# A change to a kernel

A Trainium2 kernel in raw Bass for eight cores. Each change is traced through the code before it is run; then its result is given, and at the end why.

## The inputs

From the reference program:

~~~python
D_MODEL = 2048
BATCH = 8
SEQ = 2048
DEPTH = 1
CHUNK = 64
SUB_CHUNK = 16
N_SUB = CHUNK // SUB_CHUNK
A_HEADS = 8
A_HEAD_DIM = 128
A_WIDTH = A_HEADS * A_HEAD_DIM
B_HEADS = 4
B_KEY_DIM = 128
B_VAL_DIM = 256
B_KEY_WIDTH = B_HEADS * B_KEY_DIM
B_VAL_WIDTH = B_HEADS * B_VAL_DIM
GK_RANK = 16
GATE_LOGIT_NORMALIZER = 16.0
IN_WIDTH = 4 * A_WIDTH + 2 * B_KEY_WIDTH + 2 * B_VAL_WIDTH + GK_RANK + 2 * D_MODEL
FFN_HIDDEN = -(-(8 * D_MODEL) // (3 * 256)) * 256
N_MOD = 6
EPS = 1e-6
kernel_name = "hgrn2_gla_parallel_hybrid_adaln"
def setup_inputs(seed: int = 0) -> dict:
    key = jax.random.key(seed)
    ks = jax.random.split(key, 20)
    D, L = D_MODEL, DEPTH
    def nrm(k, shape, s):
        return jax.random.normal(k, shape, jnp.float32) * s
    return {
        "x": nrm(ks[0], (BATCH, SEQ, D), 1.0),
        "c": nrm(ks[1], (BATCH, D), 1.0),
        "w_ada": nrm(ks[2], (L, D, N_MOD * D), 0.5 * D ** -0.5),
        "b_ada": nrm(ks[3], (L, N_MOD * D), 0.01),
        "norm1_w": 1.0 + nrm(ks[4], (L, D), 0.02),
        "w_in": nrm(ks[5], (L, D, IN_WIDTH), D ** -0.5),
        "w_gk2": nrm(ks[6], (L, GK_RANK, B_KEY_WIDTH), GK_RANK ** -0.5),
        "b_gk2": nrm(ks[7], (L, B_KEY_WIDTH), 0.01),
        "lb_param": nrm(ks[8], (L + 1, A_WIDTH), 0.5),
        "a_norm_w": 1.0 + nrm(ks[9], (L, A_HEAD_DIM), 0.02),
        "b_norm_w": 1.0 + nrm(ks[10], (L, B_VAL_DIM), 0.02),
        "w_up_a": nrm(ks[11], (L, A_WIDTH, D), A_WIDTH ** -0.5),
        "w_up_b": nrm(ks[12], (L, B_VAL_WIDTH, D), B_VAL_WIDTH ** -0.5),
        "w_o": nrm(ks[13], (L, D, D), D ** -0.5),
        "norm2_w": 1.0 + nrm(ks[14], (L, D), 0.02),
        "w_ffn_in": nrm(ks[15], (L, D, 2 * FFN_HIDDEN), D ** -0.5),
        "w_ffn_out": nrm(ks[16], (L, FFN_HIDDEN, D), FFN_HIDDEN ** -0.5),
        "final_norm_w": 1.0 + nrm(ks[17], (D,), 0.02),
    }
~~~

## The kernel

This version passes the check below. Parts that the changes do not touch are left out, as marked.

~~~python
import numpy as np
import concourse.bass as bass
import concourse.mybir as mybir
from concourse.bass_utils import run_bass_kernel_spmd
from contextlib import ExitStack
F32 = mybir.dt.float32
BF16 = mybir.dt.bfloat16
AF = mybir.ActivationFunctionType
ALU = mybir.AluOpType
D = 2048
T = 2048
ST = 1024
NST = T // ST
EPS = 1e-6
UNIT = 512
KB = 1024
NSLOT = 6
GK = 4
MPLAIN = 2
SM_BADA = 0
SM_N1 = 96
SM_N2 = 112
SM_NF = 128
SM_LB0 = 144
SM_LB1 = 152
SM_ANW = 160
SM_BNW = 161
SM_BGK = 163
SM_C = 167
SM_LO = 183
NSM = 184
TABLE = {AF.Tanh: 'S', AF.Silu: 'S', AF.Ln: 'L', AF.Exp: 'L'}
class Tl:
    def __init__(self, base, name, off, ncols, dtype, parts=128, p0=0, keys=None, gran=0):
        self.base, self.name, self.off, self.ncols, self.dtype = base, name, off, ncols, dtype
        self.parts, self.p0, self.fixed, self.gran = parts, p0, keys, gran
        self.esz = 2 if dtype == BF16 else 4
        size = ncols * self.esz
        if name == 'PS':
            ap = base[p0:p0 + parts, :]
            if dtype == BF16:
                ap = ap.bitcast(BF16)
            self.ap = ap[:, off // self.esz:off // self.esz + ncols]
            self.keys = keys
            return
        ap = base[p0:p0 + parts, off // 4:(off + size + 3) // 4]
        if dtype == BF16:
            ap = ap.bitcast(BF16)
        self.ap = ap
        unit = gran or UNIT
        self.keys = keys or tuple((name, unit, u) for u in range(off // unit, (off + size - 1) // unit + 1))
    def cols(self, lo, hi, p0=None, parts=None):
        return Tl(self.base, self.name, self.off + lo * self.esz, hi - lo, self.dtype,
                  self.parts if parts is None else parts, self.p0 if p0 is None else p0, self.fixed, self.gran)
class Key:
    def __init__(self, ap, keys):
        self.ap, self.keys = ap, keys
# ... lines 58 to 60 left out
LAT = {'pe': 0.21, 'act': 0.12, 'dve': 0.10, 'pool': 0.15}
class Graph:
    def __init__(self, nc, es):
        self.nc, self.es = nc, es
        self.eng = {'pe': nc.tensor, 'act': nc.scalar, 'dve': nc.vector, 'pool': nc.gpsimd, 'sp': nc.sync}
        self.ops = []
        self.lastw = {}
        self.readers = {}
        self.K = 0.0
        self.nsem = 0
    def newsem(self, name):
        self.nsem += 1
        return self.es.enter_context(self.nc.semaphore(f"{name}_{self.nsem}"))
    def op(self, eng, fns, reads=(), writes=(), cost=0.2, key=0.0, dsem=None, nbytes=0, table=None, after=(), lag=0.0):
        o = Op()
        o.lag = lag
        o.idx = len(self.ops)
        o.eng, o.cost, o.dsem, o.nbytes, o.table = eng, cost, dsem, nbytes, table
        o.fns = fns if isinstance(fns, (list, tuple)) else [fns]
        o.key = self.K + key + 1e-6 * o.idx
        preds = {}
        for t in reads:
            for k in t.keys:
                w = self.lastw.get(k)
                if w is not None:
                    preds[w] = 2
                if k[0] == 'PS':
                    for r in self.readers.get(k, ()):
                        if self.ops[r].eng != eng:
                            preds.setdefault(r, 1)
        for t in writes:
            for k in t.keys:
                w = self.lastw.get(k)
                if w is not None:
                    preds.setdefault(w, 1)
                for r in self.readers.get(k, ()):
                    preds.setdefault(r, 1)
        for a in after:
            preds.setdefault(a.idx, 1)
        preds.pop(o.idx, None)
        for t in reads:
            for k in t.keys:
                self.readers.setdefault(k, []).append(o.idx)
        for t in writes:
            for k in t.keys:
                self.lastw[k] = o.idx
                self.readers[k] = []
        o.preds = preds
        self.ops.append(o)
        return o
# ... lines 111 to 216 left out
def build_nc(trace=None):
    nc = bass.Bass("TRN2", target_bir_lowering=False)
    def din(name, shape):
        return nc.dram_tensor(name, list(shape), F32, kind="ExternalInput").ap()
# ... lines 221 to 227 left out
    w_ada_d = din("w_ada_l", [64, 128, 2048])
    w_in_d = din("w_in_l", [56, 128, 2048])
# ... lines 230 to 237 left out
    outT = nc.dram_tensor("outT", [16, 128, T], F32, kind="ExternalOutput").ap()
    with ExitStack() as es:
        g = Graph(nc, es)
        SBb = es.enter_context(nc.sbuf_tensor("SB", [128, 207 * KB // 4], F32))
        PSb = [es.enter_context(nc.psum_tensor(f"PS{i}", [128, 512], F32)) for i in range(8)]
        def sb(off, n, dt, parts=128):
            return Tl(SBb, 'SB', off, n, dt, parts)
        def bank(i, dt=F32):
            return Tl(PSb[i], 'PS', 0, 512 if dt == F32 else 1024, dt, keys=(('PS', i),))
        o = 0
        def const(n, dt, gran=0):
            nonlocal o
            t = Tl(SBb, 'SB', o, n, dt, gran=gran)
            if gran:
                t = Tl(SBb, 'SB', o, n, dt, keys=None, gran=gran)
            o += (n * t.esz + 63) // 64 * 64
            return t
# ... lines 255 to 279 left out
        WOF = 16 * KB
        HT = 44 * KB
        MG = 76 * KB
        Y = 108 * KB
        Z = 140 * KB
        def ring(off, n, cols, dt):
            esz = 2 if dt == BF16 else 4
            tiles = [sb(off + i * cols * esz, cols, dt) for i in range(n)]
            st = [0]
            def nxt():
                st[0] += 1
                return tiles[(st[0] - 1) % n]
            return nxt
        hT = [sb(HT + 2 * KB * k, 1024, BF16) for k in range(16)]
# ... lines 294 to 321 left out
        def dbank():
            dpos[0] += 1
            return dring[(dpos[0] - 1) % len(dring)]
        def sbank():
            spos[0] += 1
            return 4 + (spos[0] - 1) % 4
        wsem = [g.newsem("w") for _ in range(NSLOT)]
        wpos = [0]
        def isap(x):
            return isinstance(x, Tl)
        def act(out, in_, func, bias=None, scale=None, key=0.0):
            kw = {}
            if bias is not None:
                kw['bias'] = bias.ap if isap(bias) else bias
            if scale is not None:
                kw['scale'] = scale.ap if isap(scale) else scale
            aps = [x for x in (bias, scale) if isap(x)]
            n = in_.ncols
            cost = 0.19 + n * 0.000833 + 0.09 * len(aps)
            return g.op('act', lambda e: e.activation(out=out.ap, in_=in_.ap, func=func, **kw), reads=[in_] + aps,
                 writes=[out], cost=cost, key=key, table=TABLE.get(func))
        def tt(out, in0, in1, op, key=0.0, in1ap=None, outap=None, in0ap=None):
            return g.op('dve', lambda e: e.tensor_tensor(out=outap if outap is not None else out.ap,
                                                  in0=in0ap if in0ap is not None else in0.ap,
                                                  in1=in1ap if in1ap is not None else in1.ap, op=op),
                 reads=[in0, in1], writes=[out], cost=0.155 + in0.ncols * 0.00104, key=key)
        def padd(out, in0, in1, key=0.0):
            g.op('pool', lambda e: e.tensor_tensor(out=out.ap, in0=in0.ap, in1=in1.ap, op=ALU.add),
                 reads=[in0, in1], writes=[out], cost=0.3 + in0.ncols * 0.0027, key=key)
        def ts(out, in0, s1, s2, op0, op1, key=0.0):
            aps = [x for x in (s1, s2) if isap(x)]
            v1 = s1.ap if isap(s1) else s1
            v2 = s2.ap if isap(s2) else s2
            g.op('dve', lambda e: e.tensor_scalar(out=out.ap, in0=in0.ap, scalar1=v1, scalar2=v2, op0=op0, op1=op1),
                 reads=[in0] + aps, writes=[out], cost=0.16 + in0.ncols * 0.00052 + 0.05 * len(aps), key=key)
        def stt(out, in0, s, in1, op0, op1, key=0.0, accum=None):
            aps = [s] if isap(s) else []
            v = s.ap if isap(s) else s
            kw = {'accum_out': accum.ap} if accum is not None else {}
            return g.op('dve', lambda e: e.scalar_tensor_tensor(out=out.ap, in0=in0.ap, scalar=v, in1=in1.ap, op0=op0, op1=op1, **kw),
                 reads=[in0, in1] + aps, writes=[out] + ([accum] if accum is not None else []),
                 cost=0.2 + in0.ncols * 0.00104 + (0.1 if accum is not None else 0), key=key)
        def copy(out, in_, key=0.0, eng='dve', outap=None, inap=None, n=None):
            n = in_.ncols if n is None else n
            if eng == 'dve':
                f = 0.00052 if in_.name == 'SB' else 0.00104
                g.op('dve', lambda e: e.tensor_copy(out=outap if outap is not None else out.ap,
                                                    in_=inap if inap is not None else in_.ap),
                     reads=[in_], writes=[out], cost=0.155 + n * f, key=key)
            else:
                act(out, in_, AF.Copy, key=key)
        def dma(q, out, in_, sem, reads=(), writes=(), nbytes=0, key=0.0, after=(), lag=0.0):
            oa = out.ap if hasattr(out, 'keys') else out
            ia = in_.ap if hasattr(in_, 'keys') else in_
            return g.op(q, lambda e: e.dma_start(out=oa, in_=ia), reads=list(reads), writes=list(writes), dsem=sem,
                        nbytes=nbytes, cost=0.6, key=key, after=after, lag=lag)
        def memset(t, v):
            g.op('dve', lambda e: e.memset(t.ap, v), writes=[t], cost=0.1 + t.ncols * 0.001)
        def mm(fns, reads, writes, cost, key=0.0):
            g.op('pe', fns, reads=reads, writes=writes, cost=cost, key=key)
        hold = []
        def wload(src, ncols, key=0.0, after=(), lag=0.0):
            i = wpos[0] % NSLOT
            wpos[0] += 1
            t = sb(WOF + i * 4096, ncols, BF16)
            full = sb(WOF + i * 4096, 2048, BF16)
            dma('pool', t, src, wsem[i], writes=[full], nbytes=128 * ncols * 4, key=key - 20.0, after=list(after) + hold, lag=lag)
            return t
        def wpair(t, src, sem, key=0.0):
            dma('pool', t, src, sem, writes=[t], nbytes=512 * t.ncols, key=key - 20.0)
            return t
        def wload2(src, key=0.0, ncols=4096):
            wpos[0] += wpos[0] % 2
            i = wpos[0] % NSLOT
            wpos[0] += 2
            return wpair(sb(WOF + i * 4096, ncols, BF16), src, wsem[i], key)
        def H(t, hf):
            if isinstance(hf, tuple):
                return t.cols(hf[0], hf[0] + hf[1])
            return t.cols(hf * 512, hf * 512 + 512)
        def width(hf):
            return hf[1] if isinstance(hf, tuple) else 512
        def dense_half(w, acts, hf, evac, gk=GK):
            nk = len(acts)
            n = width(hf)
            p = bank(dbank()).cols(0, n)
            for k0 in range(0, nk, gk):
                ks = range(k0, min(nk, k0 + gk))
                fns = [(lambda e, k=k: e.matmul(p.ap, w.ap[:, k * 128:(k + 1) * 128], H(acts[k], hf).ap,
                                                start=(k == 0), stop=(k == nk - 1))) for k in ks]
                mm(fns, [w] + [H(acts[k], hf) for k in ks], [p], 0.000421 * n * len(ks))
                g.K += 0.000421 * n * len(ks)
            evac(hf, p)
        def product(p, w, acts, first, again=False):
            nk = len(acts)
            for k0 in range(0, nk, GK):
                ks = range(k0, min(nk, k0 + GK))
                fns = [(lambda e, k=k: e.matmul(p.ap, w.ap[:, k * 128:(k + 1) * 128], acts[k].ap,
                                                start=(first and k == 0), stop=(k == nk - 1),
                                                skip_group_check=again)) for k in ks]
                mm(fns, [w] + [acts[k] for k in ks], [p], 0.2154 * len(ks))
                g.K += 0.2154 * len(ks)
        def vtt(out, in0, in1, op, reads, writes, n, key=0.0):
            g.op('dve', lambda e: e.tensor_tensor(out=out, in0=in0, in1=in1, op=op), reads=reads, writes=writes,
                 cost=0.16 + n * 0.00052, key=key)
# ... lines 427 to 463 left out
        def rr(t, c):
            return t.ap.rearrange("p (n t) -> p n t", t=c)
# ... lines 466 to 480 left out
            def again():
                for i in range(hk):
                    mid = ev[i].cols(512, 1536)
                    s_ = sums[i].ap.rearrange("p (n c) -> p n c", n=1).broadcast_to([128, 2, 512])
                    vtt(rr(both[i], 512), rr(mid, 512), s_, ALU.add, [mid, sums[i]], [both[i]], 1024, key=-8.0)
            return bs, make, again
        def tt16(out, in0, in1, op, n):
            vtt(out.ap, in0.ap, in1.ap, op, [in0, in1], [out], n, key=-10.0)
        def dense(src, acts, evac, gk=GK, w=None):
            w = w or wload(src, len(acts) * 128)
            for hf in range(2):
                dense_half(w, acts, hf, evac, gk)
# ... lines 493 to 497 left out
        usem = [g.newsem("u") for _ in range(4)]
# ... lines 499 to 513 left out
        for t_ in persA + persB:
            memset(t_, 0.0)
        for t_, c_ in ((cm64, 64), (cm128, 128)):
            memset(t_, 1.0)
            g.op('dve', lambda e, t_=t_, c_=c_: e.memset(t_.ap.rearrange("p (n c) -> p n c", c=c_)[:, :, 0:1], 0.0),
                 writes=[t_], cost=0.1)
        def sm(c0, n=1):
            return smalls.cols(c0, c0 + n)
        tt(lbt, sm(SM_LB0, 8), sm(SM_LB1, 8), ALU.subtract)
        act(lbt, lbt, AF.Tanh, scale=0.5)
        ts(alpha, lbt, 0.25, 0.75, ALU.mult, ALU.add)
# ... lines 525 to 527 left out
        ts(bsc1, sm(SM_BADA + 16, 16), 1.0, None, ALU.add, ALU.bypass)
        def col(t, i):
            return t.cols(i, i + 1)
        def ada_chunk(m, w, key):
            stt(w, w, 1.0, cond, ALU.mult, ALU.mult, accum=col(modr, m), key=key)
        def norm_finish(acc, rs, hf):
            accs = acc if isinstance(acc, list) else [acc]
            p = bank(sbank()).cols(0, width(hf))
            mm([lambda e, n=n, a=a: e.matmul(p.ap, onesD.ap, H(a, hf).ap, start=(n == 0), stop=(n == len(accs) - 1))
                for n, a in enumerate(accs)], [onesD] + [H(a, hf) for a in accs], [p], 0.0018 * width(hf) * len(accs))
            act(H(rs, hf), p, AF.Ln, bias=EPS)
            act(H(rs, hf), H(rs, hf), AF.Exp, scale=-0.5)
        def phaseA_first():
            adar = ring(172 * KB, 8, 2048, BF16)
            asem = [g.newsem("a") for _ in range(8)]
            xall = [sb(Y + 4 * KB * k, 1024, F32) for k in range(16)]
            rs = sb(MG, 1024, F32)
            r_q = ring(MG + 4 * KB, 4, 1024, F32)
            nb = [bank(0), bank(1)]
            xl = [dma('sp', xall[k], xT[k, :, 0:ST], xsem[k], writes=[xall[k]], nbytes=1 << 19, key=-500) for k in range(16)]
            for k in range(16):
                q = r_q()
                act(q, xall[k], AF.Square, key=-300)
                for hf in range(2):
                    mm([lambda e, k=k, hf=hf, q=q: e.matmul(nb[hf].ap, onesD.ap, H(q, hf).ap, start=(k == 0), stop=(k == 15))],
                       [onesD, H(q, hf)], [nb[hf]], 0.87, key=-300)
            for hf in range(2):
                act(H(rs, hf), nb[hf], AF.Ln, bias=EPS, key=-300)
                act(H(rs, hf), H(rs, hf), AF.Exp, scale=-0.5, key=-300)
            ccol = sb(MG + 20 * KB, 16, BF16)
            act(ccol, sm(SM_C, 16), AF.Silu, key=-800)
            ws = []
            banks = [[bank(2 * j + hf) for hf in range(2)] for j in range(3)]
            hts = []
            gate = {1: 8, 2: 11}
            for kc in range(16):
                for i in range(2):
                    m = 16 * (1 - i) + kc
                    n = 2 * kc + i
                    w = adar()
                    dma('pool', w, w_adc_d[m], asem[n % 8], writes=[w], nbytes=1 << 20, key=-400 + n,
                        after=[xl[gate.get(n, 13)]] if 0 < n < 8 else ())
                    if n % 2 and n < 6:
                        ws.append(wload(w_in_d[(8, 0, 24)[n // 2]], 2048, key=-380 + n + 0.5, after=[xl[13]]))
                    p = bank(6 + i)
                    mm([lambda e, p=p, w=w, k=k: e.matmul(p.ap[:, 0:1], w.ap[:, k * 128:(k + 1) * 128], ccol.ap[:, k:k + 1],
                                                          start=(k == 0), stop=(k == 15)) for k in range(16)],
                       [w, ccol], [p], 1.0, key=-400)
                    if i == 0:
                        ts(col(a1, kc), p.cols(0, 1), col(bsc1, kc), sm(SM_N1 + kc), ALU.add, ALU.mult, key=-400)
                    else:
                        tt(col(mod, m), p.cols(0, 1), sm(SM_BADA + m), ALU.add, key=-400)
                for hf in range(2):
                    x = H(xall[kc], hf)
                    tt(x, x, H(rs, hf), ALU.mult, key=-350)
                for hf in range(2):
                    hts.append(act(H(hT[kc], hf), H(xall[kc], hf), AF.Identity, bias=col(mod, kc), scale=col(a1, kc), key=-350))
            for kc in range(16):
                for j in range(3):
                    for hf in range(2):
                        p = banks[j][hf]
                        mm([lambda e, p=p, j=j, hf=hf, kc=kc: e.matmul(p.ap, ws[j].ap[:, kc * 128:(kc + 1) * 128],
                                                                       H(hT[kc], hf).ap, start=(kc == 0), stop=(kc == 15))],
                           [ws[j], H(hT[kc], hf)], [p], 0.2154, key=-100)
            return banks, hts
        def next_squares(s, step):
            k, c = step // 4, step % 4
            x = sb((206, 15)[c % 2] * KB, 256, F32)
            rs = sb(40 * KB, 1024, F32)
            acc = rs.cols(c * 256, c * 256 + 256)
            dma('sp', x, xT[k, :, s * ST + c * 256:s * ST + c * 256 + 256], nsem[c % 2], writes=[x], nbytes=1 << 17, lag=4.0)
            if k:
                act(x, x, AF.Square, key=8)
                tt(acc, acc, x, ALU.add, key=8)
            else:
                act(acc, x, AF.Square, key=8)
            if k == 15 and c % 2:
                norm_finish(rs, rs, c // 2)
        def next_hidden(s, k):
            rs = sb(40 * KB, 1024, F32)
            n = k % 5
            x = sb((188 + 4 * n) * KB if n < 2 else MG + 4 * n * KB, 1024, F32)
            dma('sp', x, xT[k, :, s * ST:s * ST + ST], psem[1 + n], writes=[x], nbytes=1 << 19)
            for hf in range(2):
                tt(H(x, hf), H(x, hf), H(rs, hf), ALU.mult, key=8)
            for hf in range(2):
                act(H(hT[k], hf), H(x, hf), AF.Identity, bias=col(mod, k), scale=col(a1, k), key=8)
        class Hd:
            pass
        def scan(dst, src, mask):
            g.op('dve', lambda e: e.tensor_tensor_scan(out=dst.ap, data0=mask.ap, data1=src.ap, initial=0.0,
                                                       op0=ALU.mult, op1=ALU.add),
                 reads=[mask, src], writes=[dst], cost=1.22)
        def kdec(h, hf, eb, C):
            n = 512 // C
            b0, b1 = H(h.B0, hf), H(h.B1, hf)
            tt(b1, b0, eb, ALU.mult, outap=rr(b1, C), in0ap=rr(b0, C),
               in1ap=rr(eb, C)[:, :, C - 1:C].broadcast_to([128, n, C]))
            e_ = h.ebl.cols(hf * n, hf * n + n)
            copy(e_, eb, outap=e_.ap.rearrange("p (n o) -> p n o", o=1), inap=rr(eb, C)[:, :, C - 1:C], n=n)
        hcount = [0]
        def newhead(ne):
            h = Hd()
            h.B0, h.B1, h.B2, h.B5 = r_B0(), r_B1(), r_B2(), r_B5()
            h.B4 = [r_B4() for _ in range(ne)]
            h.ebl = ebl_t[hcount[0] % 3]
            hcount[0] += 1
            return h
        def vgroup(gi):
            ws = [wload(w_v_d[gi * 4 + i], 2048) for i in range(4)]
            vt = r_v[gi % 2]
            for tb in range(8):
                p = bank(dbank())
                for i in range(4):
                    fns = [(lambda e, i=i, j=j, p=p, tb=tb: e.matmul(p.ap, hT[4 * i + j].ap[:, tb * 128:(tb + 1) * 128],
                                                         ws[i].ap[:, j * 512:(j + 1) * 512],
                                                         start=(i == 0 and j == 0), stop=(i == 3 and j == 3)))
                           for j in range(4)]
                    mm(fns, [ws[i]] + [hT[4 * i + j].cols(tb * 128, tb * 128 + 128) for j in range(4)], [p], 0.2154 * 4)
                    g.K += 0.2154 * 4
                copy(vt.cols(tb * 512, tb * 512 + 512), p)
            return vt
        def frontA(i, h, pre={}):
            ebs = {}
            def ev_f(hf, p):
                th, b, eb, enb = r_th(), r_b(), r_eb(), r_enb()
                act(th, p, AF.Tanh, scale=0.5)
                act(b, th, AF.Ln, bias=col(alpha, i), scale=col(beta, i))
                scan(b, b, cm64)
                act(eb, b, AF.Exp)
                act(enb, b, AF.Exp, scale=-1.0)
                stt(H(h.B0, hf), th, 1.0, enb, ALU.subtract, ALU.mult)
                kdec(h, hf, eb, 64)
                ebs[hf] = eb
            def ev_q(hf, p):
                q = r_sq()
                act(q, p, AF.Silu)
                stt(H(h.B2, hf), q, col(nbeta, i), ebs[hf], ALU.mult, ALU.mult)
            def ev_g(hf, p):
                act(H(h.B4[0], hf), p, AF.Silu)
            for n_, c_, ev in (('f', 8 + i, ev_f), ('q', i, ev_q), ('g', 24 + i, ev_g)):
                if n_ in pre:
                    for hf in range(2):
                        ev(hf, pre[n_][hf])
                else:
                    dense(w_in_d[c_], hT, ev)
        def gk_low(after):
            dma('sp', wgk2, wgk2_d[:, :], csem[7], writes=[wgk2], nbytes=1 << 18, key=-30, after=after)
            dma('pool', wgkl, wgkl_d[:, :], csem[8], writes=[wgkl], nbytes=1 << 18, key=-30, after=after)
            copy(wg_hi, wgk2)
            tt(wg_lo, wgk2, wg_hi, ALU.subtract)
            for hf in range(2):
                p = bank(dbank())
                fns = [(lambda e, k=k, p=p, hf=hf: e.matmul(p.ap[32 * (k % 4):32 * (k % 4) + 32, :], wgkl.ap[:, k * 32:(k + 1) * 32],
                                                H(hT[k], hf).ap, start=(k < 4), stop=(k >= 12),
                                                tile_position=(0, 32 * (k % 4)))) for k in range(16)]
                mm(fns, [wgkl] + [H(t, hf) for t in hT], [p], 1.0)
                copy(gkh, p)
                stt(gkl[hf], gkh, sm(SM_LO), p, ALU.mult, ALU.add)
        def frontB(i, h):
            ebs, enbs = {}, {}
            for hf in range(2):
                p = bank(dbank())
                mm([lambda e, p=p, hf=hf, w_=w_, n_=n_: e.matmul(p.ap, w_.ap[:, i * 128:(i + 1) * 128], gkl[hf].ap,
                                                                 start=(n_ == 0), stop=(n_ == 1))
                    for n_, w_ in enumerate((wg_hi, wg_lo))], [wg_hi, wg_lo, gkl[hf]], [p], 0.43)
                b, eb, enb = r_b(), r_eb(), r_enb()
                act(b, p, AF.Exp, bias=col(nbgk, i), scale=-1.0)
                act(b, b, AF.Ln, bias=1.0)
                scan(b, b, cm128)
                act(eb, b, AF.Exp, scale=-1.0 / 16.0)
                act(enb, b, AF.Exp, scale=1.0 / 16.0)
                ebs[hf], enbs[hf] = eb, enb
            def ev_k(hf, p):
                tt(H(h.B0, hf), p, enbs[hf], ALU.mult)
                kdec(h, hf, ebs[hf], 128)
            def ev_q(hf, p):
                stt(H(h.B2, hf), p, 128.0 ** -0.5, ebs[hf], ALU.mult, ALU.mult)
            dense(w_in_d[36 + i], hT, ev_k)
            dense(w_in_d[32 + i], hT, ev_q)
            for ec in range(2):
                dense(w_in_d[48 + 2 * i + ec], hT, lambda hf, p, ec=ec: act(H(h.B4[ec], hf), p, AF.Silu))
        scount = [0, 0]
        def tail(h, C, dv, vt, vcol, pers, nw, ychunks):
            ne = dv // 128
            nch = 512 // C
            gs = 512 // dv
            ones = onesA if dv == 128 else onesB
            tb = bank(sbank(), BF16)
            fns = [(lambda e, b=b: e.transpose(tb.ap[:, b * 128:(b + 1) * 128], h.B1.ap[:, b * 128:(b + 1) * 128], ident.ap))
                   for b in range(8)]
            mm(fns, [h.B1, ident], [tb], 0.5)
            copy(h.B5, tb, eng='act')
            def stile(c):
                return r_S[(scount[0] + c // gs) % 3].cols((c % gs) * dv, (c % gs) * dv + dv)
            def sbf(c):
                return r_Sbf[(scount[1] + c // gs) % 4].cols((c % gs) * dv, (c % gs) * dv + dv)
            N = 2 * nch
            copy(stile(0), pers)
            for hf in range(2):
                sc = bank(sbank())
                fns = [(lambda e, j=j, b=4 * hf + j, sc=sc: e.matmul(
                    sc.ap[:, j * 128:(j + 1) * 128], h.B0.ap[:, b * 128:(b + 1) * 128],
                    h.B2.ap[:, b * 128:(b + 1) * 128], start=True, stop=True)) for j in range(4)]
                mm(fns, [H(h.B0, hf), H(h.B2, hf)], [sc], 0.25)
                B7 = r_B7()
                mk = m64 if C == 64 else m128
# ... lines 735 to 757 left out
                for ec in range(ne):
# ... lines 759 to 761 left out
                    for j in range(4):
# ... lines 763 to 767 left out
                        for cc in range(128 // C):
                            c = (128 // C) * b + cc
                            fns.append(lambda e, j=j, b=b, cc=cc, p=p, sb_=sbf(c).ap[:, ec * 128:ec * 128 + 128]: e.matmul(
                                p.ap[:, j * 128 + cc * C:j * 128 + cc * C + C], sb_,
                                h.B2.ap[:, b * 128 + cc * C:b * 128 + cc * C + C], start=False, stop=(cc == 128 // C - 1)))
                    mm(fns, [B7, H(h.B2, hf)] + [vt.cols((4 * hf + j) * 512 + vcol, (4 * hf + j) * 512 + vcol + dv) for j in range(4)]
                       + [sbf(nch * hf + k) for k in range(nch)], [p], 0.5)
                nb = bank(sbank())
                qs = []
                for ec in range(ne):
                    q = r_B8()
                    act(q, ob[ec], AF.Square)
                    qs.append(q)
                fns = [(lambda e, ec=ec, nb=nb, qs=qs: e.matmul(nb.ap, ones.ap, qs[ec].ap, start=(ec == 0), stop=(ec == ne - 1)))
                       for ec in range(ne)]
                mm(fns, [ones] + qs, [nb], 0.2154 * ne)
                rs = r_rs()
                act(rs, nb, AF.Ln, bias=EPS)
                act(rs, rs, AF.Exp, scale=-0.5)
                for ec in range(ne):
                    t_ = tt_tiles[ec]
                    stt(t_, ob[ec], sm(nw + ec), rs, ALU.mult, ALU.mult)
                    tt(H(ychunks[ec], hf), t_, H(h.B4[ec], hf), ALU.mult)
            scount[0] += N // gs
            scount[1] += N // gs
        ada_todo = []
        def ada_some(n):
            for _ in range(n):
                if ada_todo:
                    m = ada_todo.pop(0)
                    ada_chunk(m, wload(w_ada_d[m - 32], 2048, lag=5.0), 0.0)
                    blk = m // 16
                    tt(col(mod, m), col(modr, m), sm(SM_BADA + m), ALU.add, key=4.0)
                    if blk == 2:
                        ts(col(gt1h, m - 32), col(mod, m), 0.5, None, ALU.mult, ALU.bypass, key=4.0)
                    if blk == 4:
                        ts(col(a2, m - 64), col(mod, m), 1.0, sm(SM_N2 + m - 64), ALU.add, ALU.mult, key=4.0)
        banks, hts = phaseA_first()
        dma('pool', cst, cst_d[:, :], csem[2], writes=[cst], nbytes=384 * 512, after=hts[20:21])
        hold[:] = hts[26:27]
        ada_todo += list(range(32, 48)) + list(range(64, 80)) + list(range(48, 64)) + list(range(80, 96))
        for s in range(NST):
            tok0 = s * ST
            hs = {}
            vt = None
            for i in range(8):
                if i not in hs:
                    hs[i] = newhead(1)
                    if s == 0 and i == 0:
                        frontA(0, hs[0], {'f': banks[0], 'q': banks[1], 'g': banks[2]})
                        hs[1] = newhead(1)
                        frontA(1, hs[1])
                        hold[:] = []
                    else:
                        frontA(i, hs[i])
                if i % 4 == 0:
                    vt = vgroup(i // 4)
                tail(hs[i], 64, 128, vt, (i % 4) * 128, persA[i], SM_ANW, [yT[i]])
                if s == 0 and i > 1:
                    ada_some(2)
            gk_low(hts[31:] if s == 0 else ())
            for i in range(4):
                h = newhead(2)
                if i % 2 == 0:
                    vt = vgroup(2 + i // 2)
                frontB(i, h)
                tail(h, 128, 256, vt, (i % 2) * 256, persB[i], SM_BNW, [yT[8 + 2 * i], yT[9 + 2 * i]])
                if s == 0:
                    ada_some(3)
            c_tha = ring(172 * KB, 2, 512, F32)
            c_thb = ring(176 * KB, 4, 512, F32)
            c_a = ring(184 * KB, 4, 512, F32)
            c_b = ring(192 * KB, 2, 512, F32)
            c_s = ring(196 * KB, 4, 1024, BF16)
            cst = {}
            m_new = [sb(Z + KB * i, 512, BF16) for i in range(24)]
            m_rights, m_sums, _ = right_sides(hT, m_new[:8], [m_new[8 + 2 * i:10 + 2 * i] for i in range(8)])
            def upload(i, fc, src):
                if fc < MPLAIN:
                    return None
                n = 2 * i + fc % 2
                t = sb(Z + (24 + 2 * n) * KB, 1024, BF16)
                dma('pool', t, src[fc], usem[n], writes=[t], nbytes=1 << 19, key=-20.0)
                return t
            def merge_a(fc):
# ... lines 853 to 855 left out
                def ev_ua(hf, p):
                    pa[hf] = c_a()
                    stt(pa[hf], tha[hf], 1.0, p, ALU.add, ALU.mult)
                def ev_m(c11, c12, c21, c22):
                    tha[0], tha[1], thb[0], thb[1] = c11, c_tha(), c_thb(), c22
                    act(tha[1], c12, AF.Tanh, scale=0.5)
                    act(thb[0], c21, AF.Tanh, scale=0.5)
                    act(c11, c11, AF.Tanh, scale=0.5)
                    act(c22, c22, AF.Tanh, scale=0.5)
                if fc < MPLAIN:
                    for hf in range(2):
                        tha[hf] = c_tha()
                        act(tha[hf], plain(wp, 0, hT, hf), AF.Tanh, scale=0.5)
                    for hf in range(2):
                        thb[hf] = c_thb()
                        act(thb[hf], plain(wp, 1, hT, hf), AF.Tanh, scale=0.5)
                else:
                    if fc == MPLAIN:
                        dring[:] = list(range(8))
                    strassen(wp, 8, m_rights, c_s, c_tha, ev_m, c_thb)
                dense(w_upa_d[fc], yT[0:8], ev_ua, w=upload(0, fc, w_upa_d))
                if fc == MPLAIN - 1:
                    m_sums()
                if s == 0:
                    ada_some(2)
            mops = {}
            def merge_b(fc):
                thb, pa = cst[fc]
                def ev_ub(hf, p):
                    b_ = c_b()
                    stt(b_, thb[hf], 1.0, p, ALU.add, ALU.mult)
                    mops[fc] = tt(H(mg[fc], hf), pa[hf], b_, ALU.add)
                dense(w_upb_d[fc], yT[8:16], ev_ub, w=upload(1, fc, w_upb_d))
            merge_a(0)
            for fc in range(16):
                if fc + 1 < 16:
# ... lines 892 to 898 left out
            def xload(fc):
                dma('sp', xres[fc], xT[fc, :, tok0:tok0 + ST], xsem[fc], writes=[xres[fc]], nbytes=1 << 19, key=-40,
                    after=[mops[4 + fc]] if 5 < fc < 8 else ())
            def proj(fc, hfs, w):
                def ev(hf, p):
                    x = H(xres[fc], hf)
                    stt(x, p, col(gt1h, fc), x, ALU.mult, ALU.add)
                    q = d_q() if fc else H(accD, hf)
                    act(q, x, AF.Square)
                    if fc:
                        tt(H(accD, hf), H(accD, hf), q, ALU.add)
                for hf in hfs:
                    dense_half(w, mg, hf, ev)
            def h2half(hf):
                norm_finish(accD, rsD, hf)
                for fc in range(16):
                    t_ = d_t()
                    tt(t_, H(xres[fc], hf), H(rsD, hf), ALU.mult)
                    act(H(mg[fc], hf), t_, AF.Identity, bias=col(mod, 48 + fc), scale=col(a2, fc))
            for fc in range(16):
                xload(fc)
            for fc in range(10):
                proj(fc, (0, 1), wload(w_o_d[fc], 2048))
            def wextra(i, src):
                t = sb(HT + (24 + 4 * i) * KB, 2048, BF16)
                dma('pool', t, src, psem[6 + i], writes=[t], nbytes=1 << 20, key=-20.0)
                return t
            ws = [wextra(i, w_o_d[10 + i]) for i in range(2)] + [wload(w_o_d[fc], 2048) for fc in range(12, 16)]
            for hf in range(2):
                for i in range(6):
                    proj(10 + i, (hf,), ws[i])
                h2half(hf)
            dring[:] = [0, 1, 2, 3, 4, 5]
            dpos[0] = 0
            spos[0] = 2
            actT = [sb(172 * KB + 2 * KB * j, 1024, BF16) for j in range(12)]
# ... lines 935 to 937 left out
            rights, right_sums, right_again = right_sides(mg, t_new[:8], [t_new[8 + 2 * i:10 + 2 * i] for i in range(8)])
            acc3 = sb(MG + 22 * KB, 1024, F32)
            acc4 = sb(MG, 1024, F32)
            rs3 = sb(MG + 26 * KB, 1024, F32)
            q3 = ring(196 * KB, 4, 512, F32)
            nexta = [0]
            def hidden(j, hf, wp):
                sg = r_t()
                act(sg, plain(wp, 0, mg, hf), AF.Silu)
                tt(H(actT[j], hf), plain(wp, 1, mg, hf), sg, ALU.mult)
            def hidden2(j, wp):
                def evac(c11, c12, c21, c22):
                    sg = r_t()
                    act(sg, c12, AF.Silu)
                    act(c11, c11, AF.Silu)
                    tt(H(actT[j], 0), c21, c11, ALU.mult)
                    tt(H(actT[j], 1), c22, sg, ALU.mult)
                strassen(wp, 8, rights, r_s, r_t, evac)
            def ffn_out(q, fc, hfs, w):
                def ev(hf, p):
                    x = H(xres[fc], hf)
                    stt(x, p, col(mod, 80 + fc), x, ALU.mult, ALU.add)
                    if q == 3 and s + 1 < NST:
                        t_ = q3() if fc else H(acc3, hf)
                        act(t_, x, AF.Square)
                        if fc:
                            tt(H(acc3, hf), H(acc3, hf), t_, ALU.add)
                    elif q == 3:
                        a_ = H((acc3, acc4)[fc % 2], hf)
                        t_ = q3().cols(0, width(hf)) if fc > 1 else a_
                        act(t_, x, AF.Square)
                        act(x, x, AF.Copy, scale=sm(SM_NF + fc), key=2.5)
                        if fc > 1:
                            (padd if fc % 2 else lambda o_, a, b: tt(o_, a, b, ALU.add))(a_, a_, t_)
# ... lines 972 to 975 left out
            def act_sums(i):
                e0, e1, o0, o1 = [H(t, hf) for t in actT[2 * i:2 * i + 2] for hf in range(2)]
                for out, p_, q_ in ((e1, e1, e0), (a_t2[i], o1, e1), (a_t3[i], a_t2[i], e0), (a_t4[i], o0, a_t2[i])):
                    vtt(out.ap, p_.ap, q_.ap, ALU.subtract, [p_, q_], [out], 512)
# ... lines 980 to 991 left out
                def add(x, p, gt):
                    stt(x, p, gt, x, ALU.mult, ALU.add)
# ... lines 994 to 1007 left out
            def final(hf, late):
# ... lines 1009 to 1018 left out
                for f0 in ((4, 12, 0, 8) if n == 512 else (12, 0, 4, 8)):
# ... lines 1020 to 1023 left out
                    g.op('pool' if pl else 'dve',
                         lambda e, base=base, rsb=rsb: e.tensor_tensor(out=base, in0=base, in1=rsb, op=ALU.mult),
                         reads=xs + [H(rs3, hf)], writes=xs, cost=0.155 + 4 * n * (0.0027 if pl else 0.00104), key=late)
                    dma('sp', outT[f0:f0 + 4, :, tok0 + c0:tok0 + c0 + n].rearrange("f p t -> p f t"), base,
                        osm[f0], reads=xs, nbytes=512 * n * 4, key=late)
            for q in range(4):
                nj = 12 if q < 3 else 8
                if q == 3 and s + 1 == NST:
                    wq = []
                    for i, off in enumerate((40, 42, 188, 190, 192, 194, 204)):
                        wq.append(sb(off * KB, 1024, BF16))
                        dma('pool', wq[i], w_fo_d[i], qsem[i], writes=[wq[i]], nbytes=1 << 19, key=10.0 * i)
                if q:
                    right_again()
                for j in range(nj):
                    hc = q * 12 + j
                    if q == 0 and j == 0:
                        wps = [wload2(w_fi_d[0])]
                        wps.append(wpair(sb(HT + 24 * KB, 4096, BF16), w_fi_d[1], psem[6]))
                        wps.append(wload2(w_fi_d[2]))
                        for hf in range(2):
                            for i in range(3):
                                hidden(i, hf, wps[i])
                        right_sums()
                    elif q > 0 or j > 2:
                        hidden2(j, wload2(w_fi_d[hc]))
                    if s == 0 and q == 0:
                        ada_some(2 if j in (1, 4, 6, 8) else 0)
                    if s + 1 < NST and q > 0:
                        for _ in range(3 if q == 2 else 2):
                            if nexta[0] < 64:
                                next_squares(s + 1, nexta[0])
                                nexta[0] += 1
                if q < 3:
                    for i in range(6):
                        act_sums(i)
                    for i in range(8):
                        ffn_out2(i, wload2(w_fp_d[q, i], ncols=3072))
                elif s + 1 < NST:
                    for fc in range(10):
                        ffn_out(q, fc, (0, 1), wload(w_fo_d[fc], 1024))
                        next_hidden(s + 1, fc)
                    for fc in range(10, 16):
                        next_hidden(s + 1, fc)
                    ws = []
                    for i in range(2):
                        ws.append(sb(MG + 4 * i * KB, 1024, BF16))
                        dma('pool', ws[i], w_fo_d[10 + i], qsem[i], writes=[ws[i]], nbytes=1 << 19, key=-20.0)
                    ws += [wload(w_fo_d[fc], 1024) for fc in range(12, 16)]
                    for hf in range(2):
                        for i in range(6):
                            ffn_out(q, 10 + i, (hf,), ws[i])
                        final(hf, 2.0 + 6.0 * hf)
                else:
# ... lines 1078 to 1097 left out
def _colchunks(W):
    K, N = W.shape
    return np.ascontiguousarray(W.reshape(K // 128, 128, N // 128, 128).transpose(2, 1, 0, 3)).reshape(N // 128, 128, (K // 128) * 128)
def _blockpairs(W):
    K, N = W.shape
    A = W.reshape(K // 256, 2, 128, 2, N // 256, 128).transpose(4, 3, 1, 2, 0, 5)
    A = A.reshape(N // 256, 2, 2, 128, K // 2)
    return np.ascontiguousarray(np.stack([A[:, 1, 1], A[:, 0, 1], A[:, 1, 0], A[:, 0, 0]], axis=2)).reshape(N // 256, 128, 2 * K)
def _pcol(v):
    return np.ascontiguousarray(v.reshape(-1, 128).T)
def make_consts():
    ident = np.eye(128, dtype=np.float32)
    j = np.arange(128)[:, None]
    i = np.arange(128)[None, :]
    m64 = ((j // 64 == i // 64) & (j <= i)).astype(np.float32)
    m128 = (j <= i).astype(np.float32)
    return np.concatenate([ident, m64, m128], axis=1)
def prep_inputs(x, c, w_ada, b_ada, norm1_w, w_in, w_gk2, b_gk2, lb_param, a_norm_w, b_norm_w,
# ... lines 1116 to 1124 left out
    wgk2 = np.tile(f(w_gk2)[0], (8, 1))
# ... lines 1126 to 1167 left out
_NC_CACHE = {}
# ... lines 1169 to 1179 left out
~~~

## The check

Each version is built for the chip and then run in the instruction-level simulator with its race detector on. The run must end, and the outputs must be finite and agree with the reference within bounds. A version can fail by a data race, a semaphore race, a deadlock, NaN or inf, wrong values, a read of memory that it has not written, or a refusal by the build. The simulator fills memory that was never written with NaN and refuses most reads of bytes that still belong to an earlier tile.

## Change 1, to the kernel above

~~~diff
--- before.py
+++ after.py
@@ -17,6 +17,8 @@
 NSLOT = 6
 GK = 4
 MPLAIN = 2
+E1, E2 = 8, 13
+EARLY = ((0, 24), (1, 9), (1, 1), (2, 10), (2, 2), (3, 11), (8, 36), (9, 37), (10, 38), (11, 39))
 SM_BADA = 0
 SM_N1 = 96
 SM_N2 = 112
@@ -380,9 +382,13 @@
         def mm(fns, reads, writes, cost, key=0.0):
             g.op('pe', fns, reads=reads, writes=writes, cost=cost, key=key)
         hold = []
-        def wload(src, ncols, key=0.0, after=(), lag=0.0):
-            i = wpos[0] % NSLOT
-            wpos[0] += 1
+        nslot = [NSLOT]
+        def wload(src, ncols, key=0.0, after=(), lag=0.0, slot=None):
+            i = wpos[0] % nslot[0]
+            if slot is None:
+                wpos[0] += 1
+            else:
+                i = slot
             t = sb(WOF + i * 4096, ncols, BF16)
             full = sb(WOF + i * 4096, 2048, BF16)
             dma('pool', t, src, wsem[i], writes=[full], nbytes=128 * ncols * 4, key=key - 20.0, after=list(after) + hold, lag=lag)
@@ -537,6 +543,15 @@
                 for n, a in enumerate(accs)], [onesD] + [H(a, hf) for a in accs], [p], 0.0018 * width(hf) * len(accs))
             act(H(rs, hf), p, AF.Ln, bias=EPS)
             act(H(rs, hf), H(rs, hf), AF.Exp, scale=-0.5)
+        parts = {}
+        def dense_late(c, ev):
+            w = wload(w_in_d[c, :, E2 * 128:2048], 2048 - E2 * 128)
+            def add(hf, p):
+                part = H(parts[c], hf)
+                tt(part, p, part, ALU.add)
+                ev(hf, part)
+            for hf in range(2):
+                dense_half(w, hT[E2:], hf, add)
         def phaseA_first():
             adar = ring(172 * KB, 8, 2048, BF16)
             asem = [g.newsem("a") for _ in range(8)]
@@ -557,9 +572,49 @@
             ccol = sb(MG + 20 * KB, 16, BF16)
             act(ccol, sm(SM_C, 16), AF.Silu, key=-800)
             ws = []
-            banks = [[bank(2 * j + hf) for hf in range(2)] for j in range(3)]
+            banks = [[bank(2 * j + hf) for hf in range(2)] for j in range(2)]
             hts = []
             gate = {1: 8, 2: 11}
+            half = [sb(WOF + 8 * KB + 2 * KB * i, 1024, BF16) for i in range(8)]
+            hsem = wsem[2:6] + usem
+            ne = [0]
+            ebank = [0]
+            def early_load(i, stage, key):
+                k0, k1 = ((0, E1), (E1, E2))[stage]
+                t = half[ne[0] % 8]
+                dma('pool', t.cols(0, (k1 - k0) * 128), w_in_d[EARLY[i][1], :, k0 * 128:k1 * 128], hsem[ne[0] % 8],
+                    writes=[t], nbytes=(k1 - k0) << 16, key=key)
+                ne[0] += 1
+                return t
+            def early(i, stage, w):
+                k0, k1 = ((0, E1), (E1, E2))[stage]
+                for hf in range(2):
+                    p = bank(4 + ebank[0] % 3)
+                    ebank[0] += 1
+                    for q0 in range(k0, k1, GK):
+                        ks = range(q0, min(k1, q0 + GK))
+                        mm([lambda e, p=p, k=k, hf=hf: e.matmul(p.ap, w.ap[:, (k - k0) * 128:(k - k0 + 1) * 128], H(hT[k], hf).ap,
+                                                         start=(k == k0), stop=(k == k1 - 1)) for k in ks],
+                           [w] + [H(hT[k], hf) for k in ks], [p], 0.2154 * len(ks), key=-95)
+                    part = H(parts[EARLY[i][1]], hf)
+                    if stage:
+                        tt(part, p, part, ALU.add, key=-90)
+                    else:
+                        copy(part, p, key=-90)
+            for i, (h_, c_) in enumerate(EARLY):
+                parts[c_] = sb((MG + 18 * KB + 4 * KB * i) if 0 < i < 3 else Y + 4 * KB * max(0, i - 2), 1024, F32)
+            eload = {}
+            nq = [0]
+            def queue(kc):
+                m = len(EARLY)
+                n_ = {7: 2, 8: 2, 9: 2, 10: 2, 11: 2, 12: 2, 13: 2, 14: 3, 15: 3}.get(kc, 0)
+                for _ in range(n_):
+                    if nq[0] < 2 * m:
+                        st, i = nq[0] // m, nq[0] % m
+                        eload[st, i] = early_load(i, st, -400 + 2 * kc + 1.2 + 0.1 * _)
+                        early_todo.append((i, st, eload[st, i]))
+                        nq[0] += 1
+            early_todo = []
             for kc in range(16):
                 for i in range(2):
                     m = 16 * (1 - i) + kc
@@ -567,9 +622,9 @@
                     w = adar()
                     dma('pool', w, w_adc_d[m], asem[n % 8], writes=[w], nbytes=1 << 20, key=-400 + n,
                         after=[xl[gate.get(n, 13)]] if 0 < n < 8 else ())
-                    if n % 2 and n < 6:
-                        ws.append(wload(w_in_d[(8, 0, 24)[n // 2]], 2048, key=-380 + n + 0.5, after=[xl[13]]))
-                    p = bank(6 + i)
+                    if n < 2:
+                        ws.append(wload(w_in_d[(8, 0)[n]], 2048, key=-380 + 2 * n + 1.5, after=[xl[13]]))
+                    p = bank(7)
                     mm([lambda e, p=p, w=w, k=k: e.matmul(p.ap[:, 0:1], w.ap[:, k * 128:(k + 1) * 128], ccol.ap[:, k:k + 1],
                                                           start=(k == 0), stop=(k == 15)) for k in range(16)],
                        [w, ccol], [p], 1.0, key=-400)
@@ -582,13 +637,16 @@
                     tt(x, x, H(rs, hf), ALU.mult, key=-350)
                 for hf in range(2):
                     hts.append(act(H(hT[kc], hf), H(xall[kc], hf), AF.Identity, bias=col(mod, kc), scale=col(a1, kc), key=-350))
-            for kc in range(16):
-                for j in range(3):
+                for j in range(2):
                     for hf in range(2):
                         p = banks[j][hf]
                         mm([lambda e, p=p, j=j, hf=hf, kc=kc: e.matmul(p.ap, ws[j].ap[:, kc * 128:(kc + 1) * 128],
                                                                        H(hT[kc], hf).ap, start=(kc == 0), stop=(kc == 15))],
                            [ws[j], H(hT[kc], hf)], [p], 0.2154, key=-100)
+                queue(kc)
+                while early_todo and (early_todo[0][1] == 0 or kc >= E2 - 1):
+                    early(*early_todo.pop(0))
+            assert not early_todo and nq[0] == 2 * len(EARLY)
             return banks, hts
         def next_squares(s, step):
             k, c = step // 4, step % 4
@@ -669,6 +727,8 @@
                 if n_ in pre:
                     for hf in range(2):
                         ev(hf, pre[n_][hf])
+                elif c_ in parts:
+                    dense_late(c_, ev)
                 else:
                     dense(w_in_d[c_], hT, ev)
         def gk_low(after):
@@ -703,7 +763,10 @@
                 kdec(h, hf, ebs[hf], 128)
             def ev_q(hf, p):
                 stt(H(h.B2, hf), p, 128.0 ** -0.5, ebs[hf], ALU.mult, ALU.mult)
-            dense(w_in_d[36 + i], hT, ev_k)
+            if 36 + i in parts:
+                dense_late(36 + i, ev_k)
+            else:
+                dense(w_in_d[36 + i], hT, ev_k)
             dense(w_in_d[32 + i], hT, ev_q)
             for ec in range(2):
                 dense(w_in_d[48 + 2 * i + ec], hT, lambda hf, p, ec=ec: act(H(h.B4[ec], hf), p, AF.Silu))
@@ -795,7 +858,7 @@
             for _ in range(n):
                 if ada_todo:
                     m = ada_todo.pop(0)
-                    ada_chunk(m, wload(w_ada_d[m - 32], 2048, lag=5.0), 0.0)
+                    ada_chunk(m, wload(w_ada_d[m - 32], 2048, lag=5.0, slot=5 if nslot[0] == 5 else None), 0.0)
                     blk = m // 16
                     tt(col(mod, m), col(modr, m), sm(SM_BADA + m), ALU.add, key=4.0)
                     if blk == 2:
@@ -803,6 +866,7 @@
                     if blk == 4:
                         ts(col(a2, m - 64), col(mod, m), 1.0, sm(SM_N2 + m - 64), ALU.add, ALU.mult, key=4.0)
         banks, hts = phaseA_first()
+        nslot[0] = 5
         dma('pool', cst, cst_d[:, :], csem[2], writes=[cst], nbytes=384 * 512, after=hts[20:21])
         hold[:] = hts[26:27]
         ada_todo += list(range(32, 48)) + list(range(64, 80)) + list(range(48, 64)) + list(range(80, 96))
@@ -814,7 +878,7 @@
                 if i not in hs:
                     hs[i] = newhead(1)
                     if s == 0 and i == 0:
-                        frontA(0, hs[0], {'f': banks[0], 'q': banks[1], 'g': banks[2]})
+                        frontA(0, hs[0], {'f': banks[0], 'q': banks[1]})
                         hs[1] = newhead(1)
                         frontA(1, hs[1])
                         hold[:] = []
@@ -823,8 +887,8 @@
                 if i % 4 == 0:
                     vt = vgroup(i // 4)
                 tail(hs[i], 64, 128, vt, (i % 4) * 128, persA[i], SM_ANW, [yT[i]])
-                if s == 0 and i > 1:
-                    ada_some(2)
+                if s == 0:
+                    ada_some((0, 0, 0, 1, 2, 2, 2, 2)[i])
             gk_low(hts[31:] if s == 0 else ())
             for i in range(4):
                 h = newhead(2)
@@ -833,7 +897,9 @@
                 frontB(i, h)
                 tail(h, 128, 256, vt, (i % 2) * 256, persB[i], SM_BNW, [yT[8 + 2 * i], yT[9 + 2 * i]])
                 if s == 0:
-                    ada_some(3)
+                    ada_some((4, 4, 3, 0)[i])
+            parts.clear()
+            nslot[0] = NSLOT
             c_tha = ring(172 * KB, 2, 512, F32)
             c_thb = ring(176 * KB, 4, 512, F32)
             c_a = ring(184 * KB, 4, 512, F32)
@@ -876,7 +942,7 @@
                 dense(w_upa_d[fc], yT[0:8], ev_ua, w=upload(0, fc, w_upa_d))
                 if fc == MPLAIN - 1:
                     m_sums()
-                if s == 0:
+                if s == 0 and fc > 0:
                     ada_some(2)
             mops = {}
             def merge_b(fc):
@@ -919,6 +985,8 @@
                 xload(fc)
             for fc in range(10):
                 proj(fc, (0, 1), wload(w_o_d[fc], 2048))
+                if s == 0 and 5 < fc:
+                    ada_some(1)
             def wextra(i, src):
                 t = sb(HT + (24 + 4 * i) * KB, 2048, BF16)
                 dma('pool', t, src, psem[6 + i], writes=[t], nbytes=1 << 20, key=-20.0)
@@ -1048,7 +1116,7 @@
                     elif q > 0 or j > 2:
                         hidden2(j, wload2(w_fi_d[hc]))
                     if s == 0 and q == 0:
-                        ada_some(2 if j in (1, 4, 6, 8) else 0)
+                        ada_some(2 if j in (3, 5, 7, 8, 9) else 0)
                     if s + 1 < NST and q > 0:
                         for _ in range(3 if q == 2 else 2):
                             if nexta[0] < 64:
~~~

### Trace

1. Hunks in order.
 - `E1, E2 = 8, 13` and ten `EARLY` entries.
 - `wload` gains `slot` and `nslot`.
 - `dense_late` loads 384 columns and adds an F32 partial.
 - `phaseA_first` keeps banks 0-3 for two products. It gets eight 2 KiB `half` tiles over ring slots 2-5, `hsem = wsem[2:6] + usem`, early products in banks 4-6, ada products in bank 7, and partials at MG and Y.
 - `frontA` and `frontB` use `dense_late`.
 - `ada_some` uses slot 5 while `nslot` is 5; its call counts move.
 - `parts.clear()` and `nslot[0] = NSLOT` follow the B heads.

2. Early loop counts. `queue` adds 2 for kc 7 to 13 (14), then 3 and 3, so 20 = 2*10 and the assert holds. At kc=7 loads 0 and 1 are stage 0 and read hT[0..7], written by then in program order. Loads 10 and 11 come at kc=12, where stage 1 reads hT[8..12], also written. Loads 17, 18, 19 come at kc=15. Load 8 rewrites `half[0]` after load 0's products, which `op` tracks through `readers`. The index `(k - k0) * 128` stays within 1024 or 640 loaded columns.

3. Do the partial sums cover all 16 chunks? Stage 0 copies chunks 0-7 and stage 1 adds 8-12. `dense_late` loads columns 1664 to 2048 and gives `hT[13:]` to `dense_half`, where k runs 0..2 with start at 0 and stop at 2. That covers 13-15. The add has one PSUM input and one SBUF input on VectorE, legal for that engine, and the following activations read F32 SBUF. Arithmetic is complete.

4. Are partials overwritten before use? Chunk 24 lies at Y..Y+4K over xall[0], whose last read is at kc=0. Chunk 39 is at Y+28K over xall[7], read at kc=7, while its stage 0 runs at kc=11. Chunks 9 and 1 lie at MG+22K and MG+26K, past `ccol` at MG+20K. The layout of yT and the head rings is left out; the head numbers in `EARLY` fit a 2 KiB-per-chunk yT at Y. Nothing printed contradicts that.

5. PSUM. Banks 0-3 hold the long accumulations, 4-6 rotate, and 7 takes each ada column. The Trainium skill's PSUM page says a first matmul clears written-bits over the bank's written quadrants. Bank 7 groups are never open together: each product waits for the DVE reader of the last through the `('PS', 7)` key. `early` likewise finishes one bank's group before its evacuation, and reuse three halves later has a WAR edge. No bank is shared by two open groups.

6. Ada totals. A heads 1+2+2+2+2 = 9, B heads 4+4+3 = 11, merge 15*2 = 30, projection fc 6..9 = 4, feed-forward 5*2 = 10: 64 in all. `gt1h` needs the first 16 before `proj`, and 20 are done. `h2half` needs 48, and 54 are done. `mod[80+]` is needed only after q=0's hidden loop, when all 64 are traced. `wload2` still starts on an even slot after the reset to six.

7. Semaphores. `half[n % 8]` starts at WOF + 8 KiB + 2 KiB*(n%8). Ring slot 2 covers halves 0,1; slot 3 covers 2,3; slot 4 covers 4,5; slot 5 covers 6,7. The semaphores are per half: half 0 wsem[2], half 1 wsem[3], half 2 wsem[4], half 3 wsem[5], halves 4-7 usem[0..3]. Memory and semaphore no longer pair up. Last users: half 0 load 16, half 1 load 17, half 2 load 18, half 3 load 19, halves 4-7 loads 12-15.

8. First ring loads afterwards. `wpos` is 2 and `nslot` 5, so chunk 24 takes slot 2, chunk 9 slot 3, chunk 1 slot 4. Slot 2 on wsem[2] waits for load 16's products, so that semaphore is settled. Slot 3 on wsem[3] waits for products of loads 18 and 19; PE order normally puts load 17's products before those. Slot 4 is different. It writes halves 4 and 5, so its predecessors are the products of loads 12 and 13 plus `hold` (kc 13's activation). It increments wsem[4], last used by load 18 into half 2, 28-30 KiB into the partition, disjoint from slot 4's 32-36 KiB.

9. Does anything order load 18's completion before the slot-4 load? `op` builds predecessors only from tile keys and `after`; `dsem` is stored and adds no edge. `schedule` and `emit` are left out and could add one, but nothing printed shows it. Load 18 itself waits on load 10's products, not the reverse. Keys: load 13 is near -372.7, load 18 near -368.7, with ada loads 28 to 31 (-372 to -369, 1 MiB each) and loads 14-17 between. Slot 4's key is about -17, so load 18 is probably issued first. Its data queues behind about 4 MiB, whereas load 13's products need only hT[12] and their own weights. The slot-4 load can thus become ready while load 18 is in flight.

10. Could Pool order close this? Were slot 3's load issued first, Pool would have waited for products of loads 18 and 19, and slot 4 would be safe. But slot 3's predecessors finish later than slot 4's, and a scheduler taking ready work can issue slot 4 first. Issue on one queue is not completion: the Trainium skill's DMA page warns that two in-flight DMAs sharing a semaphore can satisfy a wait through the wrong one's engine increments. Here PE's wait for load 18 on wsem[4] could be met partly by slot 4's sixteen. Slot 5 with wsem[5] (load 19) is used only by late ada loads, after Pool has passed slot 3's wait.

11. Weighing. Arithmetic, partial lifetimes, banks and ada order close on the printed lines, subject to the unseen ring layout. The outstanding fault is wsem[4] shared by load 18 and chunk 1's slot-4 load with no printed ordering edge. It would be met early in the run as a semaphore race, unless the unseen scheduler serializes same-semaphore DMAs or happens to place slot 3 first. The forecast is a semaphore race, with moderate confidence.

Verdict before the run: it fails with a semaphore race (chance of passing: 39 in 100).

### Result

The version failed with a semaphore race.

~~~text
SemaphoreRace: PE (I-1494) waits for semaphore $104 w_5 >= 48, which can be met by Pool (I-1321) (incremented it to 48) and also by Pool (I-1414) (incremented it to 64): on hardware the wait may pass after either.
~~~

## Trying a fix

Steps 7 to 10 found it: w_5 is likely `wsem[4]`, I-1321 load 18 (third on half 2, 48), and I-1414 chunk 1's slot-4 load (64). The repair pairs every half with semaphores of its own slot, covering halves 1 and 3 too, so each slot reload waits for those readers.

~~~diff
--- before.py
+++ after.py
@@ -577,5 +577,5 @@
             gate = {1: 8, 2: 11}
             half = [sb(WOF + 8 * KB + 2 * KB * i, 1024, BF16) for i in range(8)]
-            hsem = wsem[2:6] + usem
+            hsem = [x for pair in zip(wsem[2:6], usem) for x in pair]
             ne = [0]
             ebank = [0]
~~~

Half 2i now uses `wsem[2 + i]` inside slot 2+i, and half 2i+1 uses `usem[i]`. A slot load writes `full` over both, so its readers' edges place its increment after PE's waits. All eight semaphores stay distinct. The later `upload` use of `usem` comes behind those ring loads in Pool's order. What remains is a value fault or an overlap with the left-out head rings that the race hid; a pass is more likely. Chance of passing: 80 in 100.

The patched version passed the check.

The pass confirms the re-pairing as a cure; the patched version was not run on a chip. It adds no operation and no edge in `op`, and keeps every part of the change. The cause's "semaphores of its own slot" holds for the even halves only: the odd ones count on `usem`, which belongs to no ring slot. That `upload` comes behind the ring loads "in Pool's order" is a guess at the left-out scheduler.

## Why change 1 failed

The rule is that in-flight DMAs sharing a semaphore can fill each other's count; it comes from the message and the Trainium skill's DMA page. So where a wait counts only a semaphore's previous load, its next load must be ordered behind that wait, or behind the increments which that wait counts. In the kernel before the change every printed load on `wsem[i]` covered slot i (a `wload2` load also reaches into slot i+1), and the write-after-read edge protected it.

On a chip. PE could multiply half-landed weights; not run.

The trace in hindsight. Steps 7 to 9 decided it: the half-to-semaphore list and the missing edge between load 18 and the slot-4 load. The result settles step 9's open doubt: no sufficient ordering was added.

Step 9, "behind about 4 MiB": its own list is four ada loads (4 MiB) plus loads 14 to 17 at 320 KiB, 5.25 MiB. Step 9, "need only hT[12]": stage 1 reads `hT[8]` to `hT[12]`.

Step 10, "used only by late ada loads": after `nslot[0] = NSLOT` ordinary `wload` and `wload2` calls use slot 5 too. Its claim that Pool has already passed slot 3's wait is a guess, since lines 111 to 216 are left out. Step 4's yT layout also rested on left-out lines; the patched version's pass shows no fault there.

Step 6, "20 are done": that is the count after the B heads; by `proj` the merge's 30 have made it 50. Step 3, "the following activations": for chunks 36 to 39 the reader is VectorE's multiply in `ev_k`. Neither changes the verdict.

To carry over. When a change re-tiles a buffer ring at a finer grain but reuses the ring's DMA semaphores, check that each semaphore's successive loads touch overlapping bytes, or are otherwise ordered behind the previous load's consumer or its completion.
